# A change to a kernel

A Trainium2 kernel in Tile. Each change is traced through the code before it is run; then its result is given, and at the end why.

## The inputs

From the reference program:

~~~python
D_MODEL = 1024
BATCH = 1
SEQ = 1024
DEPTH = 1
DEC_BATCH = 1
DEC_SEQ = 32
PAST_LEN = 512
CHUNK = 64
WINDOW = 128
N_HEADS = 8
N_KV_HEADS = 2
HEAD_DIM = 64
ATT_W = N_HEADS * HEAD_DIM
KV_W = N_KV_HEADS * HEAD_DIM
CONV_W = 512
CONV_K = 3
X_HEADS = 4
X_HEAD_DIM = 128
X_W = X_HEADS * X_HEAD_DIM
N_MEM = 256
N_BRANCH = 3
EPS = 1e-6
SPLIT_SIZES = (ATT_W, KV_W, KV_W, ATT_W, CONV_W, CONV_W, CONV_W, CONV_W, X_W, X_W, N_BRANCH * D_MODEL)
IN_W = sum(SPLIT_SIZES)
SPLIT_POINTS = tuple(int(p) for p in np.cumsum(SPLIT_SIZES)[:-1])
kernel_name = 'hybrid_swa_sink_shortconv_memxattn_stream_step'
_drawn_inputs = setup_inputs
def setup_inputs(seed: int = 0) -> dict:
    key = jax.random.key(seed)
    ks = jax.random.split(key, 24)
    f32 = jnp.float32
    win = min(WINDOW, PAST_LEN)
    nrm = lambda k, shape, s: (jax.random.normal(k, shape, f32) * s).astype(f32)
    return {
        'x_prompt': nrm(ks[0], (BATCH, SEQ, D_MODEL), 1.0),
        'x_sample': nrm(ks[1], (DEC_BATCH, DEC_SEQ, D_MODEL), 1.0),
        'cache_attn_k': nrm(ks[2], (DEPTH, DEC_BATCH, win, N_KV_HEADS, HEAD_DIM), 1.0),
        'cache_attn_v': nrm(ks[3], (DEPTH, DEC_BATCH, win, N_KV_HEADS, HEAD_DIM), 1.0),
        'cache_conv': nrm(ks[4], (DEPTH, DEC_BATCH, CONV_K - 1, CONV_W), 1.0),
        'cache_mem_k': nrm(ks[5], (DEPTH, DEC_BATCH, N_MEM, X_HEADS, X_HEAD_DIM), 1.0),
        'cache_mem_v': nrm(ks[6], (DEPTH, DEC_BATCH, N_MEM, X_HEADS, X_HEAD_DIM), 1.0),
        'mem_prompt': nrm(ks[7], (BATCH, N_MEM, D_MODEL), 1.0),
        'norm_g': 1.0 + nrm(ks[8], (DEPTH, D_MODEL), 0.02),
        'w_in': nrm(ks[9], (DEPTH, D_MODEL, IN_W), D_MODEL ** -0.5),
        'attn_sink': nrm(ks[10], (DEPTH, N_HEADS), 0.5),
        'w_pa': nrm(ks[11], (DEPTH, ATT_W, D_MODEL), ATT_W ** -0.5),
        'conv_w': nrm(ks[12], (DEPTH, CONV_K, CONV_W), CONV_K ** -0.5),
        'conv_b': nrm(ks[13], (DEPTH, CONV_W), 0.01),
        'w_pb': nrm(ks[14], (DEPTH, CONV_W, D_MODEL), CONV_W ** -0.5),
        'mem_norm_g': 1.0 + nrm(ks[15], (DEPTH, D_MODEL), 0.02),
        'w_mk': nrm(ks[16], (DEPTH, D_MODEL, X_W), D_MODEL ** -0.5),
        'w_mv': nrm(ks[17], (DEPTH, D_MODEL, X_W), D_MODEL ** -0.5),
        'w_px': nrm(ks[18], (DEPTH, X_W, D_MODEL), X_W ** -0.5),
        'w_out': nrm(ks[19], (DEPTH, D_MODEL, D_MODEL), D_MODEL ** -0.5),
        'final_g': 1.0 + nrm(ks[20], (D_MODEL,), 0.02),
    }
def setup_inputs(seed=0):
    import zlib
    import numpy as np
    out = dict(_drawn_inputs(seed))
    spreads = {}
    factors = {'attn_sink': 8.0,
     'conv_b': 8.0,
     'mem_norm_g': 8.174,
     'final_g': 8.72,
     'cache_attn_k': 2.996}
    for name, (base, spread) in spreads.items():
        noise = np.random.default_rng([zlib.crc32(name.encode()), seed]).standard_normal(out[name].shape)
        drawn = base * np.exp(spread * noise) if base else spread * noise
        out[name] = __import__('jax').numpy.asarray(drawn.astype(out[name].dtype))
    for name, factor in factors.items():
        out[name] = (out[name] * factor).astype(out[name].dtype)
    return out
~~~

## The kernel

This version passes the check below. Parts that the changes do not touch are left out, as marked.

~~~python
import numpy as np
import concourse.bass as bass
import concourse.tile as tile
from concourse import mybir
F32 = mybir.dt.float32
F32R = mybir.dt.float32r
AF = mybir.ActivationFunctionType
ALU = mybir.AluOpType
AX = mybir.AxisListType
PSUM = bass.MemoryType.PSUM
DRAM = bass.MemoryType.DRAM
D = 1024
NP = 1024
NS = 32
NT = NP + NS
H = 264
CH = 352
NCH = 3
EPS = 1e-6
BIG = 1e30
XS = 128.0 ** -0.5
T_K, T_V, T_Q, T_GA, T_XQ, T_GX = 0, 1, 2, 6, 10, 14
T_CC, T_HH, T_BB, T_GB, T_MG = 18, 22, 26, 30, 34
C_G, C_MG, C_HALF, C_ONE, C_NSL, C_FG, C_IDENT, C_W = 0, 8, 16, 17, 18, 20, 28, 156
B11, T2, B21, T1, T3, B22, T4 = range(7)
def stream_kernel(tc, A, O):
# ... lines 27 to 29 left out
    with ExitStack() as ctx:
        sb = ctx.enter_context(tc.tile_pool(name="sb", bufs=1))
        sm = ctx.enter_context(tc.tile_pool(name="sm", bufs=2))
        dr = ctx.enter_context(tc.tile_pool(name="dr", bufs=1, space=DRAM))
        pp = ctx.enter_context(tc.tile_pool(name="pp", bufs=1, space=PSUM))
        pq = ctx.enter_context(tc.tile_pool(name="pq", bufs=4, space=PSUM))
        def move(out, in_):
            out, in_ = (x.bitcast(F32) if x.dtype == F32R else x for x in (out, in_))
            sp.dma_start(out=out, in_=in_)
        def dram(name, shape, dt=F32):
            return dr.tile(shape, dt, name=name, tag=name)
        Qd, XQd = dram("Qd", [4, 2, 128, NT], F32R), dram("XQd", [4, 2, 128, NT], F32R)
        Kd, Vd = dram("Kd", [2, 128, NT], F32R), dram("Vd", [9, 128, 2, 128], F32R)
# ... lines 43 to 46 left out
        def half(tag, name, dt=F32, bufs=2, shape=(128, 528)):
            return sb.tile(list(shape), dt, name=name, tag=tag, bufs=bufs)
        def s2_tile(name, shape=(128, 528), dt=F32):
            return half("s2", name, dt, 3, shape)
        turns = [0]
        def bank2(name, i=None):
            if i is None:
                i = turns[0] = 1 - turns[0]
            return pp.tile([128, 2, 512], F32, name=name, tag=f"P{i}")
        def bank(name, shape=(128, 512)):
            return pq.tile(list(shape), F32, name=name, tag="Q")
        def xslot(i, name, dt=F32, n=NT):
            return sb.tile([128, n], dt, name=name, tag=f"X{i}")
        cst = sb.tile([128, C_W], F32, name="cst")
# ... lines 61 to 70 left out
        def sub_lo(eng, lo, x, hi):
            eng.tensor_tensor(out=lo, in0=x, in1=hi.bitcast(F32), op=ALU.subtract)
        def mm3(out, lh, ll, rh, rl, first, last, free=False):
            pe.matmul(out, lh, rh, start=first, stop=False, skip_group_check=free)
            pe.matmul(out, lh, rl, start=False, stop=False, skip_group_check=free)
            pe.matmul(out, ll, rh, start=False, stop=last, skip_group_check=free)
        def raw_load(src, name, width=512):
            r = sb.tile([128, width], F32, name=name, tag="raw", bufs=5)
            move(out=r, in_=src)
            return r
        lon = [0]
        def w_pair(src, name, eng=None):
            n = src.shape[1]
            hi = sb.tile([128, n], F32R, name=f"wh{name}", tag="whi", bufs=4)
            lo = sb.tile([128, n], F32R, name=f"wl{name}", tag="wlo", bufs=4)
            act.copy(hi, src)
            sub_lo(eng or pool, lo, src, hi)
            return hi, lo
        class Weights:
            def __init__(self, nm, pieces, comb=None, engs=None):
                self.nm, self.pieces, self.raws, self.eng, self.engs = nm, pieces, None, comb or pool, engs or [pool] * 7
            def load(self):
                if self.raws is None:
                    self.raws = [raw_load(p, f"r{self.nm}_{i}") for i, p in enumerate(self.pieces)]
            def comb(self, i, a, b, op):
                s = sb.tile([128, 512], F32, name=f"S{i}_{self.nm}", tag="S", bufs=3)
                self.eng.tensor_tensor(out=s, in0=a, in1=b, op=op)
                return s
# ... lines 99 to 117 left out
        jobs, made, at = [], [], [0]
        def pair(ahead=2):
            i = at[0]
            at[0] += 1
            while len(made) < min(i + 1 + ahead, len(jobs)):
                w, j = jobs[len(made)]
                made.append(w.make(j))
                n = len(made) + 4
                if n < len(jobs):
                    jobs[n][0].load()
            return made[i]
        XA = [[[None, None] for _ in range(7)] for _ in range(2)]
        def quad(t, s, cs):
            if len(cs) == 2:
                return t[:, s * 528:(s + 1) * 528].rearrange("p (c h) -> p c h", c=2)
            return t[:, s * H:(s + 1) * H]
        def pv(ps, cs):
            return ps[:, :, :H] if len(cs) == 2 else ps[:, 0, :H]
        def flat(t, cs):
            return t[:, 0:528].rearrange("p (c h) -> p c h", c=2) if len(cs) == 2 else t[:, 0:H]
        def product(ps, cs, j, w, first, last):
            for i, c in enumerate(cs):
                for k in range(4):
                    kc = slice(k * 128, (k + 1) * 128)
                    mm3(ps[:, i, :H], w[0][:, kc], w[1][:, kc], XA[c][j][0][k], XA[c][j][1][k],
                        first and k == 0, last and k == 3, True)
        late, now = [], [0]
        def defer(n, fn):
            late.append((now[0] + n, fn))
        def step(st):
            st()
            now[0] += 1
            due = [x for x in late if x[0] <= now[0]]
            late[:] = [x for x in late if x[0] > now[0]]
            for _, fn in due:
                fn()
        gn = [0]
        def group(nm, cs, out_tile, c11, done):
            st = {}
            gn[0] += 1
            one_ = gn[0] % 2
            turns[0] = one_
            def acc(nm_, i):
                if len(cs) == 1 and nm_ in ("pa", "pc"):
                    return bank(f"{nm_}{nm}", (128, 1, 512))
                return bank2(f"{nm_}{nm}", i)
            def total(tile, s, ps, first):
                q = quad(st[tile], s, cs)
                dve.tensor_tensor(out=q, in0=pv(ps, cs), in1=flat(st["u2"], cs) if first else q, op=ALU.add)
            def s0():
                st["a"], st["b"] = out_tile(0), out_tile(1)
                st["pa"] = acc("pa", one_)
                product(st["pa"], cs, B11, pair(), True, True)
                st["u2"] = half("u2", f"u2{nm}")
                act.copy(flat(st["u2"], cs), pv(st["pa"], cs))
            def s1():
                p = acc("pb", 1 - one_)
                product(p, cs, T2, pair(), True, True)
                u = flat(st["u2"], cs)
                dve.tensor_tensor(out=u, in0=pv(p, cs), in1=u, op=ALU.add)
            def s2():
                product(st["pa"], cs, B21, pair(), False, True)
                c11(quad(st["a"], 0, cs), pv(st["pa"], cs))
            def s3():
                st["pc"] = acc("pc", 1 - one_)
                product(st["pc"], cs, T1, pair(), True, True)
                total("b", 1, st["pc"], True)
            def s4():
                st["pd"] = acc("pd", one_)
                product(st["pd"], cs, T3, pair(), True, True)
                total("b", 1, st["pd"], False)
            def s5():
                product(st["pc"], cs, B22, pair(), False, True)
                total("a", 1, st["pc"], True)
                done(0, st["a"])
            def s6():
                product(st["pd"], cs, T4, pair(), False, True)
                total("b", 0, st["pd"], True)
                done(1, st["b"])
            return [s0, s1, s2, s3, s4, s5, s6]
        def o_tile(nm):
            return lambda i: sb.tile([128, NT], F32, name=f"o{nm}_{i}", tag="O", bufs=4)
        def in_pieces(fa, fb):
            return [A["w_in"][x] for x in (2 * fa, 2 * fb, 2 * fb + 1, 2 * fa + 1)]
        c0, c1, both = (0,), (1,), (0, 1)
        def tanh_half(out, x):
            act.activation(out, x, AF.Tanh, scale=0.5)
        def one_plus(out, t, x):
            dve.scalar_tensor_tensor(out=out, in0=t, scalar=1.0, in1=x, op0=ALU.add, op1=ALU.mult)
        def split_out(dst, x, scale, nm, n):
            hi = half("pth", f"eh{nm}", F32R)[:, :n]
            lo = half("ptl", f"el{nm}", F32R)[:, :n]
            act.activation(hi, x, AF.Copy, scale=scale)
            dve.scalar_tensor_tensor(out=lo, in0=x, scalar=scale, in1=hi.bitcast(F32), op0=ALU.mult, op1=ALU.subtract)
            move(out=dst(0), in_=hi)
            move(out=dst(1), in_=lo)
        def q_group(nm, t, dst, scale):
            def done(i, o):
                for s in range(2):
                    sl = slice(s * 528, (s + 1) * 528)
                    split_out(lambda l: dst[t + i, l][:, sl], o[:, sl], scale, f"{nm}{i}{s}", 528)
            return group(nm, both, o_tile(nm), act.copy, done)
        def gate_group(nm, t, dst):
            def done(i, o):
                for s in range(2):
                    x = o[:, s * 528:(s + 1) * 528]
                    g = s2_tile(f"g{nm}{i}{s}")
                    tanh_half(g, x)
                    one_plus(x, g, x)
                move(out=dst[t + i], in_=o)
            return group(nm, both, o_tile(nm), act.copy, done)
        CV = {}
        def conv_in_group(f):
            def tap(acc, n, dst, src):
                dve.scalar_tensor_tensor(out=acc[:, dst], in0=src, scalar=cw[:, f, n:n + 1], in1=acc[:, dst],
                                         op0=ALU.mult, op1=ALU.add)
            def taps(u, acc):
                for a, b in ((0, NP), (NP, NT)):
                    for n, d in ((1, 1), (0, 2)):
                        tap(acc, n, slice(a + d, b), u[:, a:b - d])
                tap(acc, 0, slice(NP, NP + 2), cw[:, f, 4:6])
                tap(acc, 1, slice(NP, NP + 1), cw[:, f, 5:6])
            def done(i, o):
                if i == 0:
                    CV["cc"] = o
                    return
                u, acc = CV["cc"], o
                dve.tensor_tensor(out=u, in0=u, in1=o, op=ALU.mult)
                pool.tensor_copy(nco[:, f, 0:2], u[:, NP - 2:NP])
                pool.tensor_copy(nco[:, f, 2:4], u[:, NT - 2:NT])
                CV["acc"] = acc
                defer(1, lambda: act.activation(acc, u, AF.Identity, scale=cw[:, f, 2:3], bias=cw[:, f, 3:4]))
                defer(2, lambda: taps(u, acc))
            return group(f"ch{f}", both, o_tile(f"ch{f}"), act.copy, done)
        def conv_out_group(f):
            def done(i, o):
                acc = CV["acc"]
                if i == 0:
                    pool.tensor_tensor(out=acc, in0=acc, in1=o, op=ALU.mult)
                    return
                for s in range(2):
                    sl = slice(s * 528, (s + 1) * 528)
                    g = s2_tile(f"gb{f}{s}")
                    tanh_half(g, o[:, sl])
                    one_plus(o[:, sl], g, o[:, sl])
                    pool.tensor_tensor(out=o[:, sl], in0=o[:, sl], in1=acc[:, sl], op=ALU.mult)
                move(out=BOd[f], in_=o)
            return group(f"bg{f}", both, o_tile(f"bg{f}"), act.copy, done)
        def mg_group(nm, t):
            def done(i, o):
                x = o[:, 528:] if i == 0 else o
                tanh_half(x, x)
                move(out=MGd[t + i], in_=o)
            return group(nm, both, o_tile(nm), tanh_half, done)
        def q_direct(nm, t):
            for i in range(2):
                w = [w_pair(raw_load(A["w_in"][2 * (T_Q + t + i) + h], f"r{nm}{i}{h}"), f"{nm}{i}{h}", dve)
                     for h in range(2)]
                for c in range(2):
                    ps = bank2(f"pd{nm}{c}{i}")
                    for s in range(2):
                        for kh in range(2):
                            hi, lo = w[kh]
                            for k in range(4):
                                kc = slice(k * 128, (k + 1) * 128)
                                xh, xl = (x[k] for x in XD[c, kh, s])
                                mm3(ps[:, s, :H], hi[:, kc], lo[:, kc], xh, xl, kh + k == 0, kh == 1 and k == 3)
                    hi, lo = (half(tag, f"{tag}{nm}{c}{i}", F32R).rearrange("p (s h) -> p s h", s=2)
                              for tag in ("pth", "ptl"))
                    act.activation(hi, ps[:, :, :H], AF.Copy, scale=0.125)
                    dve.scalar_tensor_tensor(out=lo, in0=ps[:, :, :H], scalar=0.125, in1=hi.bitcast(F32), op0=ALU.mult,
                                             op1=ALU.subtract)
                    for l, x in enumerate((hi, lo)):
                        move(out=Qd[t + i, l].rearrange("p (s c h) -> p s c h", s=2, c=2)[:, :, c], in_=x)
                    yield
        def kv_group(nm, f2):
            w = [w_pair(raw_load(A["w_in"][2 * f + h], f"rkv{f}{h}"), f"kv{f}{h}", dve) for f in f2 for h in range(2)]
            o = [o_tile(nm)(i) for i in range(2)]
            for c in range(2):
                for i in range(2):
                    ps = bank2(f"pd{nm}{c}{i}")
                    for s in range(2):
                        for kh in range(2):
                            hi, lo = w[2 * i + kh]
                            for k in range(4):
                                kc = slice(k * 128, (k + 1) * 128)
                                xh, xl = (x[k] for x in XD[c, kh, s])
                                mm3(ps[:, s, :H], hi[:, kc], lo[:, kc], xh, xl, kh + k == 0, kh == 1 and k == 3)
                    act.copy(o[i].rearrange("p (s c h) -> p s c h", s=2, c=2)[:, :, c], ps[:, :, :H])
                if c == 0:
                    yield
            yield
            move(out=O["attn_k"], in_=o[0][:, 896:1056])
            move(out=O["attn_v"], in_=o[1][:, 896:1056])
            for s in range(2):
                sl = slice(s * 528, (s + 1) * 528)
                split_out(lambda l: Kd[l][:, sl], o[0][:, sl], 1.0, f"{nm}{s}", 528)
                yield
            for j in range(3):
                tiles = [4 * j + i for i in range(4)] if j < 2 else [8]
                n, m = (128, 4) if j < 2 else (NS, 1)
                ps = bank(f"vt{j}").rearrange("p (a b) -> p a b", a=4)
                for i, tt in enumerate(tiles):
                    pe.transpose(ps[:n, i, :], o[1][:, tt * 128:tt * 128 + n], ident)
                hi = half("pth", f"vh{j}", F32R)[:, :512].rearrange("p (a b) -> p a b", a=4)
                lo = half("ptl", f"vl{j}", F32R)[:, :512].rearrange("p (a b) -> p a b", a=4)
                act.copy(hi[:n, :m], ps[:n, :m])
                sub_lo(dve, lo[:n, :m], ps[:n, :m], hi[:n, :m])
                for l, x in enumerate((hi, lo)):
                    move(out=Vd[tiles[0]:tiles[0] + m, :n, l].rearrange("a p d -> p a d"), in_=x[:n, :m])
                yield
        def column_rstd(parts, cols, w, nm):
            ps = bank(f"cs{nm}")
            for j in range(cols):
                for i, a in enumerate(parts):
                    pe.matmul(ps[:w, 2 * j:2 * j + 2], a[:, j * w:(j + 1) * w], one.broadcast_to([128, 2]),
                              start=i == 0, stop=i == len(parts) - 1)
            va = sm.tile([128, 6], F32, name=f"va{nm}", tag="va")
            pv_ = ps[:w, :2 * cols].rearrange("p (j t) -> p j t", t=2)
            dve.tensor_scalar(out=va[:w, :cols].unsqueeze(2), in0=pv_[:, :, 0:1], scalar1=1.0 / D, scalar2=EPS,
                              op0=ALU.mult, op1=ALU.add)
            rs = sm.tile([128, 6], F32, name=f"rs{nm}", tag="rs", bufs=3)
            pool.tensor_tensor(out=rs[:w, :cols], in0=va[:w, :cols], in1=nhalf[:w].broadcast_to([w, cols]), op=ALU.pow)
            return rs
        def spread(out, rs, j, w):
            pe.matmul(out, rs[:w, j:j + 1].broadcast_to([w, 128]), ident[:w, :w], start=True, stop=True)
        def r_chunk(parts, nm):
            rs = column_rstd(parts, 6, 88, nm)
            ps = bank2(f"rp{nm}")
            for j in range(6):
                spread(ps[:, j // 3, (j % 3) * 88:(j % 3 + 1) * 88], rs, j, 88)
            r = half("u2", f"R{nm}")
            act.copy(r.rearrange("p (s h) -> p s h", s=2), ps[:, :, :H])
            return r
        def slot(c, j, l):
            return 14 * c + 2 * j + l
        XR = {}
        def x_load(c, kp, tag):
            t = xslot(tag, f"xr{c}_{kp}")
            move(out=t, in_=A["xT"][c, kp])
            XR.setdefault(c, []).append(t)
        def xk(c, k):
            return XR[c][k // 2][:, (k % 2) * 528:(k % 2 + 1) * 528]
        def x_squares(c):
            tot = None
            for k in range(8):
                s = half("gt", f"sq{c}_{k}", F32, 3)
                act.activation(s, xk(c, k), AF.Square)
                if tot is None:
                    tot = s
                else:
                    dve.tensor_tensor(out=tot, in0=tot, in1=s, op=ALU.add)
            return tot
        def x_norm(c, R):
            for k in range(8):
                dve.scalar_tensor_tensor(out=xk(c, k), in0=xk(c, k), scalar=cst[:, C_G + k:C_G + k + 1], in1=R,
                                         op0=ALU.mult, op1=ALU.mult)
        def xb(c, kh, s, kk):
            return XR[c][2 * kh + kk].rearrange("p (k s h) -> p k s h", k=2, s=2)[:, :, s]
        def operand(c, j, tiles=None):
            hi, lo = tiles or [xslot(slot(c, j, l), f"x{'hl'[l]}{c}_{j}", F32R) for l in range(2)]
            if tiles is None:
                XA[c][j] = [[t[:, k * H:(k + 1) * H] for k in range(4)] for t in (hi, lo)]
            return hi, lo
        XD = {}
        def put(op, kk, src):
            hi, lo = (t[:, kk * 528:(kk + 1) * 528].rearrange("p (k h) -> p k h", k=2) for t in op)
            act.copy(hi, src)
            sub_lo(dve, lo, src, hi)
        def x_blocks(c, b12):
            ops = {}
            for kh, s, j in ((0, 0, B11), (0, 1, None), (1, 0, B21), (1, 1, B22)):
                ops[kh, s] = op = operand(c, j, b12 if j is None else None)
                XD[c, kh, s] = [[t[:, k * H:(k + 1) * H] for k in range(4)] for t in op]
            for kh in range(2):
                for kk in range(2):
                    for s in range(2):
                        put(ops[kh, s], kk, xb(c, kh, s, kk))
        def x_sums(c):
            def comb(out, a, b):
                dve.tensor_tensor(out=out, in0=a, in1=b, op=ALU.subtract)
            def pieces(tag):
                return [half(tag, f"{tag}t{c}{kk}").rearrange("p (k h) -> p k h", k=2) for kk in range(2)]
# ... lines 401 to 414 left out
            for kk in range(2):
                put(t4, kk, u[kk])
        MT, MS, mps = [], {}, {}
        def mem_load(i):
            t = half(("qh", "kw", "vw", "ao")[i], f"memt{i}")[:, :512]
            move(out=t, in_=A["memT"][:, i * 512:(i + 1) * 512])
            MT.append(t)
        def mem_scale(i):
            s = s2_tile(f"msq{i}")[:, :512]
            act.activation(s, MT[i], AF.Square)
            if i == 0:
                MS["acc"] = s
            else:
                dve.tensor_tensor(out=MS["acc"], in0=MS["acc"], in1=s, op=ALU.add)
            for k in range(2):
                v = MT[i][:, k * 256:(k + 1) * 256]
                g = cst[:, C_MG + 2 * i + k:C_MG + 2 * i + k + 1]
                act.activation(v, v, AF.Copy, scale=g)
        def mt(k):
            return MT[k // 2][:, (k % 2) * 256:(k % 2 + 1) * 256]
        def mv_step(k, w):
            if k == 0:
                for m in range(2):
                    mps[m] = bank(f"mvp{m}")
            for m in range(2):
                pe.matmul(mps[m], mt(k)[:, m * 128:(m + 1) * 128], w, start=k == 0, stop=k == 7)
        def mem_w(src, name, tag, bufs):
            t = sb.tile([128, 528 if tag in ("qh", "kw", "vw", "ao") else 512], F32, name=name, tag=tag, bufs=bufs)[:, :512]
            move(out=t, in_=src)
            return t
        def mem_rstd():
            MS["rs"] = rs = column_rstd([MS["acc"][:, :256], MS["acc"][:, 256:]], 2, 128, "m")
            ps = bank("rpm")
            for m in range(2):
                spread(ps[:, m * 128:(m + 1) * 128], rs, m, 128)
            MS["rm"] = rm = s2_tile("rm")[:, :256]
            act.copy(rm, ps[:, :256])
        def mv_out():
            for m in range(2):
                mo = s2_tile(f"mvo{m}")[:, :512]
                act.activation(mo, mps[m], AF.Copy, scale=MS["rs"][:, m:m + 1])
                move(out=O["mem_v"][m], in_=mo)
                hi = half("pth", f"mvh{m}", F32R)[:, :512]
                lo = half("ptl", f"mvl{m}", F32R)[:, :512]
                act.copy(hi, mo)
                sub_lo(dve, lo, mo, hi)
                for l, x in enumerate((hi, lo)):
                    move(out=MVd[:, :, m, l].rearrange("h p d -> p h d"),
                         in_=x.rearrange("p (h d) -> p h d", h=4))
        def mk_step(f):
            w = wmk[2 * f:2 * f + 2]
            if f % 2 == 0:
                mps["k", f // 2] = bank(f"mkp{f}")
            ps = mps["k", f // 2][:, (f % 2) * 256:(f % 2 + 1) * 256]
            for k in range(8):
                cs = slice((k % 4) * 128, (k % 4 + 1) * 128)
                pe.matmul(ps, w[k // 4][:, cs], mt(k), start=k == 0, stop=k == 7, skip_group_check=True)
        def mk_out():
            for g in range(2):
                mo = s2_tile(f"mko{g}")[:, :512]
                mv_, rm = mo.rearrange("p (f n) -> p f n", f=2), MS["rm"].unsqueeze(1).broadcast_to([128, 2, 256])
                dve.tensor_tensor(out=mv_, in0=mps["k", g].rearrange("p (f n) -> p f n", f=2), in1=rm, op=ALU.mult)
                move(out=O["mem_k"][2 * g:2 * g + 2].rearrange("f p n -> p f n"), in_=mv_)
                hi = half("pth", f"mkh{g}", F32R)[:, :512]
                lo = half("ptl", f"mkl{g}", F32R)[:, :512]
                act.copy(hi, mo)
                sub_lo(dve, lo, mo, hi)
                for l, x in enumerate((hi, lo)):
                    move(out=MKd[2 * g:2 * g + 2, :, l].rearrange("f p n -> p f n"),
                         in_=x.rearrange("p (f n) -> p f n", f=2))
        def softmax(s2v, src, n, w, cols, nmx, scale, den):
            for j in range(cols):
                act.activation(s2v[:n, j, :w], src[:n, j, :w], AF.Exp, bias=nmx[:n, j:j + 1], scale=scale,
                               accum_out=den[:n, j:j + 1])
        def normalise(s2v, n, w, cols, rd):
            for j in range(cols):
                act.activation(s2v[:n, j, :w], s2v[:n, j, :w], AF.Copy, scale=rd[:n, j:j + 1])
        def split_pt(ps, nm, n, p=128):
            h = half("pth", f"pth{nm}", F32R)
            l = half("ptl", f"ptl{nm}", F32R)
            act.copy(h[:p, n], ps[:p, n])
            sub_lo(dve, l[:p, n], ps[:p, n], h[:p, n])
            return h, l
        def sink_column(s2v, w, skt):
            act.copy(s2v[:, :, w:w + 1], skt.unsqueeze(2))
        def sink_norm(s2v, n, w, nm):
            mx = sm.tile([128, 4], F32, name=f"mx{nm}", tag="mx", bufs=3)
            dve.tensor_reduce(out=mx[:n, :2], in_=s2v[:n, :2, :w + 1], axis=AX.X, op=ALU.max, negate=True)
            den = sm.tile([128, 4], F32, name=f"den{nm}", tag="den", bufs=3)
            softmax(s2v, s2v, n, w + 1, 2, mx, 1.0, den)
            rd = sm.tile([128, 4], F32, name=f"rd{nm}", tag="rd", bufs=3)
            dve.reciprocal(rd[:n, :2], den[:n, :2])
            normalise(s2v, n, w, 2, rd)
        def cross_softmax(Sv, s2v, n, cols, nm):
            mx = sm.tile([128, 4], F32, name=f"mx{nm}", tag="mx", bufs=3)
            dve.tensor_reduce(out=mx[:n, :cols], in_=Sv[:n, :cols], axis=AX.X, op=ALU.max, negate=True)
            dve.tensor_scalar(out=mx[:n, :cols], in0=mx[:n, :cols], scalar1=XS, scalar2=None, op0=ALU.mult)
            den = sm.tile([128, 4], F32, name=f"den{nm}", tag="den", bufs=3)
            softmax(s2v, Sv, n, 256, cols, mx, XS, den)
            rd = sm.tile([128, 4], F32, name=f"rd{nm}", tag="rd", bufs=3)
            dve.reciprocal(rd[:n, :cols], den[:n, :cols])
            normalise(s2v, n, 256, cols, rd)
        C = {}
        KV, QT = {}, {}
        class Window:
            def __init__(self, b, t):
                self.b, self.t, self.nm = b, t, f"w{b}_{t}"
# ... lines 522 to 540 left out
            def scores(self):
# ... lines 542 to 545 left out
                S = [bank(f"S{nm}_{kv}") for kv in range(2)]
# ... lines 547 to 556 left out
            def turn(self):
                ps = bank(f"pt{self.nm}").rearrange("p (a k q) -> p a k q", a=2, k=2)
                self.m = self.w // 128
                for a in range(self.m):
                    for kv in range(2):
                        pe.transpose(ps[:, a, kv], self.s2[:, kv, a * 128:(a + 1) * 128], ident)
                self.p = split_pt(ps.rearrange("p a k q -> p (a k q)"), self.nm, slice(0, self.m * 256))
# ... lines 564 to 577 left out
        class WindowSample:
# ... lines 579 to 597 left out
            def scores(self):
                S = [bank(f"Ss{kv}") for kv in range(2)]
                qv = self.q.rearrange("p l t n -> p l (t n)")
                for kv in range(2):
                    r = slice(kv * 64, (kv + 1) * 64)
                    mm3(S[kv][:, :160], qv[r, 0], qv[r, 1], self.k[r, 0], self.k[r, 1], True, True)
                self.s2 = s2 = s2_tile("ss").rearrange("p (k j) -> p k j", k=2)
                sink_column(s2, 160, C["sks"])
                for kv in range(2):
                    dve.scalar_tensor_tensor(out=s2[:, kv, :160], in0=self.dist, scalar=nsl[:, kv:kv + 1],
                                             in1=S[kv][:, :160], op0=ALU.mult, op1=ALU.add)
                sink_norm(s2, 128, 160, "ws")
            def turn(self):
                ps = bank("pts")
                for kv in range(2):
                    pe.transpose(ps[:, kv * 128:(kv + 1) * 128], self.s2[:, kv, 0:128], ident)
                for kv in range(2):
                    pe.transpose(ps[:NS, 256 + kv * 128:256 + (kv + 1) * 128], self.s2[:, kv, 128:160], ident)
                h = half("pth", "pths", F32R)
                l = half("ptl", "ptls", F32R)
                for n, c in ((128, slice(0, 256)), (NS, slice(256, 512))):
                    act.copy(h[:n, c], ps[:n, c])
                    sub_lo(dve, l[:n, c], ps[:n, c], h[:n, c])
                self.p = h, l
            def out(self):
                h, l = self.p
                o = bank("os")
                mm3(o[:, :256], self.v[:, 0, 0], self.v[:, 0, 1], h[:, :256], l[:, :256], True, False)
                mm3(o[:, :256], self.v[:NS, 1, 0], self.v[:NS, 1, 1], h[:NS, 256:512], l[:NS, 256:512], False, True)
                for kv in range(2):
                    r = slice(kv * 64, (kv + 1) * 64)
                    ov = o[r, kv * 128:(kv + 1) * 128].rearrange("p (t q) -> p t q", t=4)
                    dve.tensor_tensor(out=self.ao[r], in0=ov, in1=self.ga[r], op=ALU.mult)
                move(out=AOd[:, :, NP:NT].rearrange("t p n -> p t n"), in_=self.ao)
        MKV = {}
        class Cross:
            def __init__(self, h, u):
                self.h, self.u, self.nm = h, u, f"x{h}_{u}"
# ... lines 636 to 649 left out
            def scores(self):
                mk = MKV[self.h][0]
                S = bank(f"S{self.nm}").rearrange("p (c j) -> p c j", c=2)
                for i in range(2):
                    qs = slice(i * 128, (i + 1) * 128)
                    mm3(S[:, i], self.q[:, 0, qs], self.q[:, 1, qs], mk[:, 0], mk[:, 1], True, True)
                self.s2 = s2_tile(f"s{self.nm}")[:, :512].rearrange("p (c j) -> p c j", c=2)
                cross_softmax(S, self.s2, 128, 2, self.nm)
            def turn(self):
                ps = bank(f"pt{self.nm}")
                for m in range(2):
                    for i in range(2):
                        c = (2 * m + i) * 128
                        pe.transpose(ps[:, c:c + 128], self.s2[:, i, m * 128:(m + 1) * 128], ident)
                self.p = split_pt(ps, self.nm, slice(0, 512))
            def out(self):
                mv = MKV[self.h][1]
                o = bank(f"o{self.nm}")[:, :256]
                for m in range(2):
                    c = slice(m * 256, (m + 1) * 256)
                    mm3(o, mv[:, m, 0], mv[:, m, 1], self.p[0][:, c], self.p[1][:, c], m == 0, m == 1)
                dve.tensor_tensor(out=self.ao, in0=o, in1=self.g, op=ALU.mult)
                move(out=XOd[self.h, :, self.ts], in_=self.ao)
        class CrossSample:
            def __init__(self, g):
                self.g, self.nm = g, f"xs{g}"
            def load(self):
# ... lines 677 to 679 left out
                for l in range(2):
                    move(out=self.q[:, l], in_=XQd[hs, l, :, ts].rearrange("h p n -> p h n"))
                self.gx = half("gt", f"g{self.nm}", F32, 3)[:, :256][:, :64].rearrange("p (h n) -> p h n", h=2)
                move(out=self.gx, in_=GXd[hs, :, ts].rearrange("h p n -> p h n"))
                self.ao = half("ao", f"xo{self.nm}")[:, :64].rearrange("p (h n) -> p h n", h=2)
# ... lines 685 to 694 left out
            def scores(self):
                S = bank(f"S{self.nm}").rearrange("p (c j) -> p c j", c=2)
                for h in range(2):
                    c = slice(h * 256, (h + 1) * 256)
                    mm3(S[:NS, h], self.q[:, 0, h], self.q[:, 1, h], self.mk[0][:, c], self.mk[1][:, c], True, True)
                self.s2 = s2_tile(f"s{self.nm}")[:, :512].rearrange("p (c j) -> p c j", c=2)
                cross_softmax(S, self.s2, NS, 2, self.nm)
            def turn(self):
                ps = bank(f"pt{self.nm}")
                for m in range(2):
                    for h in range(2):
                        c = (m * 2 + h) * NS
                        pe.transpose(ps[:, c:c + NS], self.s2[:NS, h, m * 128:(m + 1) * 128], ident[:NS, :NS])
                self.p = split_pt(ps, self.nm, slice(0, 4 * NS))
            def out(self):
                o = bank(f"o{self.nm}")[:, :64].rearrange("p (h n) -> p h n", h=2)
                for m in range(2):
                    for a, b in ((0, 0), (0, 1), (1, 0)):
                        for h in range(2):
                            cs = slice((m * 2 + h) * NS, (m * 2 + h + 1) * NS)
                            hs = slice(m * 256 + h * 128, m * 256 + (h + 1) * 128)
                            pe.matmul(o[:, h], self.mv[a][:, hs], self.p[b][:, cs],
                                      start=(m == 0 and a + b == 0 and h == 0), stop=(m == 1 and a == 1 and h == 1))
                dve.tensor_tensor(out=self.ao, in0=o, in1=self.gx, op=ALU.mult)
                move(out=XOd[2 * self.g:2 * self.g + 2, :, NP:NT].rearrange("h p n -> p h n"), in_=self.ao)
        G = []
        def add(nm, fa, fb, steps):
            w = Weights(nm, in_pieces(fa, fb))
            jobs.extend((w, j) for j in range(7))
            G.append(steps)
        cw = sb.tile([128, 4, 6], F32, name="cw")
        nco = sb.tile([128, 4, 4], F32, name="nco")
        add("q2", T_Q + 2, T_Q + 3, q_group("q2", 2, Qd, 0.125))
        for t in (0, 2):
            add(f"ga{t}", T_GA + t, T_GA + t + 1, gate_group(f"ga{t}", t, GAd))
        n_first = len(G)
        for t in (0, 2):
            add(f"xq{t}", T_XQ + t, T_XQ + t + 1, q_group(f"x{t}", t, XQd, 1.0))
        for t in (0, 2):
            add(f"gx{t}", T_GX + t, T_GX + t + 1, gate_group(f"gx{t}", t, GXd))
        for f in range(4):
            add(f"ch{f}", T_CC + f, T_HH + f, conv_in_group(f))
            add(f"bg{f}", T_BB + f, T_GB + f, conv_out_group(f))
        for t in range(0, 24, 2):
            add(f"mg{t}", T_MG + t, T_MG + t + 1, mg_group(f"mg{t}", t))
        move(out=cst, in_=A["consts"])
        wmv = []
        for i in range(4):
            mem_load(i)
            for k in (2 * i, 2 * i + 1):
                wmv.append(mem_w(A["w_mv"][k], f"rmv{k}", ("whi", "wlo")[k // 4], 4))
                if 0 < k < 5:
                    x_load(0, k - 1, slot(1, (T1, T2)[(k - 1) // 2], (k - 1) % 2))
        for k in range(4):
            x_load(1, k, slot(1, (T4, T3)[k // 2], k % 2))
        wmk = [mem_w(A["w_mk"][k], f"rmk{k}", *(("S", 3), ("qh", 2), ("kw", 2), ("vw", 2), ("ao", 2), ("raw", 5))[max(k - 2, 0)])
               for k in range(8)]
        for i in range(4):
            mem_scale(i)
            for k in (2 * i, 2 * i + 1):
                mv_step(k, wmv[k])
        sq = [x_squares(c) for c in range(2)]
        R0 = r_chunk([sq[0]], "x0")
        mk_step(0)
        x_norm(0, R0)
        mem_rstd()
        mk_step(1)
        R1 = r_chunk([sq[1]], "x1")
        x_blocks(0, [xslot(slot(0, T4, l), f"b12{l}", F32R) for l in range(2)])
        kv = kv_group("kv", (T_K, T_V))
        mk_step(2)
        mk_step(3)
        x_norm(1, R1)
        mk_out()
        next(kv)
        mv_out()
        x_blocks(1, [sb.tile([128, NT], F32R, name=f"b12c1{l}", tag="O", bufs=4) for l in range(2)])
        next(kv)
        x_sums(0)
        qd = q_direct("q0", 0)
        next(qd)
        x_sums(1)
        for _ in range(3):
            next(qd)
            next(kv, None)
        C["dist"] = sb.tile([128, 256], F32, name="dist")
        move(out=C["dist"], in_=A["dists"][:, :256])
        sk = sb.tile([128, 10], F32, name="sk")
        move(out=sk, in_=A["sinks"])
        move(out=cw, in_=A["convc"])
        C["skp"], C["sks"] = sk[:, 0:8].rearrange("p (t k) -> p t k", t=4), sk[:, 8:10]
        for i in range(n_first):
            for n, st in enumerate(G[i]):
                step(st)
                if i == 0:
                    next(kv, None)
        win = [Window(b, t) for b in range(8) for t in range(4)]
        units = win + [WindowSample()] + [Cross(h, u) for h in range(4) for u in range(4)] + [CrossSample(0), CrossSample(1)]
# ... lines 793 to 795 left out
        end = events[-1][0] + 1
        for i, st in enumerate(steps):
            step(st)
            while events and events[0][0] * (len(steps) - 8) <= i * end:
# ... lines 800 to 802 left out
        SRC = AOd, BOd, XOd
        BR = {(0, 0): (0, 1, 14, 15), (0, 2): (2, 3, 16, 17), (0, 1): (4, 5, 18, 19),
              (1, 0): (8, 9, 22, 23), (1, 2): (10, 11, 24, 25), (1, 1): (12, 13, 26, 27)}
        ZX = 6, 7, 20, 21
        RAW = "qh", "kw", "vw", "ao", "pth", "ptl"
        def branch(c, br):
            t = [[xslot(BR[c, br][2 * l + kp], f"br{c}{br}{l}{kp}", F32R) for kp in range(2)] for l in range(2)]
            for k in range(4):
                r = half(RAW[(4 * (3 * c + br) + k) % 6], f"bw{c}{br}{k}")
                move(out=r.rearrange("p (s h) -> p s h", s=2),
                     in_=SRC[br][k].rearrange("p (s c h) -> p s c h", s=2, c=2)[:, :, c])
                hi, lo = (t[l][k // 2][:, (k % 2) * 528:(k % 2 + 1) * 528] for l in range(2))
                act.activation(hi, r, AF.Copy, scale=0.25)
                dve.scalar_tensor_tensor(out=lo, in0=r, scalar=0.25, in1=hi.bitcast(F32), op0=ALU.mult,
                                         op1=ALU.subtract)
            return t
# ... lines 819 to 823 left out
        def piece(i):
            for n in range(i, min(i + 5, len(pieces))):
                if n not in praw:
                    praw[n] = raw_load(pieces[n], f"rp{n}")
                    if n < 48:
                        c, br, f = yseq[n]
                        ysg[n] = sg = half("gt", f"sg{n}", F32, 3) if n % 2 else s2_tile(f"sg{n}")
                        move(out=sg.rearrange("p (s h) -> p s h", s=2),
                             in_=MGd[8 * br + f].rearrange("p (s c h) -> p s c h", s=2, c=2)[:, :, c])
# ... lines 833 to 837 left out
        def z_tile(c, f):
            if (c, f // 2) not in ZS:
                nm = f"z{c}_{f // 2}"
                ZS[c, f // 2] = sb.tile([128, NT], F32, name=nm, tag="O", bufs=4) if c else xslot(ZX[f // 2], nm)
            return ZS[c, f // 2][:, (f % 2) * 528:(f % 2 + 1) * 528]
        def z_split(c, f):
            if f % 2 == 0:
                home = (BR[c, 0] + BR[c, 2])[f:f + 2]
                ZO[c, f // 2] = [xslot(home[l], f"zo{c}{f}{l}", F32R) for l in range(2)]
            hi, lo = (t[:, (f % 2) * 528:(f % 2 + 1) * 528] for t in ZO[c, f // 2])
            z = z_tile(c, f)
            act.copy(hi, z)
            sub_lo(dve, lo, z, hi)
        def y_tile(i, bt):
            c, br, f = yseq[i]
            wh, wl = piece(i)
            ps = bank2(f"y{i}")
            for s in range(2):
                for k in range(4):
# ... lines 857 to 861 left out
            if br == 0:
                one_plus(zv, sv, pv_)
            else:
                one_plus(pv_, sv, pv_)
                dve.tensor_tensor(out=zv, in0=pv_, in1=zv, op=ALU.add)
# ... lines 867 to 870 left out
        ahead = {0: (0, 2), 6: (0, 1), 14: (1, 0), 22: (1, 2), 30: (1, 1)}
        for i, (c, br, f) in enumerate(yseq):
            if i in ahead:
                bt[ahead[i]] = branch(*ahead[i])
            y_tile(i, bt[c, br])
        RT, SQ = {}, {}
        def result(c, g):
            return RT[c, g // 2][:, (g % 2) * 528:(g % 2 + 1) * 528]
        def residual(c):
            for p in range(4):
                RT[c, p] = t = xslot(BR[c, 1][p], f"res{c}{p}")
                move(out=t, in_=A["xT"][c, p])
        def out_tile(n):
            c, s, f = oseq[n]
            w = [piece(48 + 2 * n + h) for h in range(2)]
            ss = range(2) if s is None else (s,)
            ps = bank2(f"wo{n}") if s is None else bank(f"wo{n}", (128, 1, 512))
            for i, s_ in enumerate(ss):
                for k in range(8):
                    kc = slice((k % 4) * 128, (k % 4 + 1) * 128)
                    ts = slice((k % 2) * 528 + s_ * H, (k % 2) * 528 + (s_ + 1) * H)
                    zh, zl = (t[:, ts] for t in ZO[c, k // 2])
                    mm3(ps[:, i, :H], w[k // 4][0][:, kc], w[k // 4][1][:, kc], zh, zl, k == 0, k == 7)
            sl = slice(ss[0] * H, (ss[-1] + 1) * H)
            r = result(c, f)[:, sl]
            rv = r.rearrange("p (s h) -> p s h", h=H)
            dve.tensor_tensor(out=rv, in0=ps[:, :, :H], in1=rv, op=ALU.add)
            q = s2_tile(f"rsq{n}")[:, :len(ss) * H]
            act.activation(q, r, AF.Square)
            if f:
                dve.tensor_tensor(out=q, in0=q, in1=SQ[c, s], op=ALU.add)
            SQ[c, s] = q
            if f in (0, 2, 4):
                act.activation(r, r, AF.Copy, scale=cst[:, C_FG + f:C_FG + f + 1])
        def finish(c, s):
            nm = f"o{c}{s}"
            q = SQ[0, None][:, s * H:(s + 1) * H] if c == 0 else SQ[c, s]
            rs = column_rstd([q], 3, 88, nm)
            ps = bank(f"rp{nm}")[:, :H]
            for j in range(3):
                spread(ps[:, j * 88:(j + 1) * 88], rs, j, 88)
            R = half("u2", f"R{nm}")[:, :H]
            act.copy(R, ps)
            for g in range(8):
                r = result(c, g)[:, s * H:(s + 1) * H]
                if g in (0, 2, 4):
                    pool.tensor_tensor(out=r, in0=r, in1=R, op=ALU.mult)
                else:
                    dve.scalar_tensor_tensor(out=r, in0=r, scalar=cst[:, C_FG + g:C_FG + g + 1], in1=ps, op0=ALU.mult,
                                             op1=ALU.mult)
                move(out=O["yT"][c, g][:, s * H:(s + 1) * H], in_=r)
        residual(0)
        residual(1)
        for n in range(len(oseq)):
            out_tile(n)
            if n in (9, 10):
                finish(0, n - 9)
            if n == 17:
                finish(1, 0)
        finish(1, 1)
def _tiles(w):
    k, n = w.shape[0] // 128, w.shape[1] // 128
    return w.reshape(k, 128, n, 128).transpose(2, 1, 0, 3)
def _halves(w):
    return _tiles(w).reshape(-1, 128, 2, 512).transpose(0, 2, 1, 3).reshape(-1, 128, 512)
def _w_in(w_in, heads):
    q, k, v, ga, bb, cc, hh, gb, xq, gx, mg = np.split(
        w_in, [512, 640, 768, 1280, 1792, 2304, 2816, 3328, 3840, 4352], axis=1)
    return _halves(np.concatenate([k, v, q[:, heads], ga[:, heads], xq, gx, cc, hh, bb, gb, mg], axis=1))
def _consts(x):
    c = np.zeros((128, C_W), np.float32)
    c[:, C_IDENT:C_IDENT + 128] = np.eye(128)
    for kv in range(2):
        c[:, C_NSL + kv] = -(2.0 ** -(kv * 4 + np.arange(128) // 32 + 1.0))
    c[:, C_HALF] = -0.5
    c[:, C_ONE] = 1.0
    c[:, C_G:C_G + 8] = x["norm_g"][0].reshape(8, 128).T
    c[:, C_MG:C_MG + 8] = x["mem_norm_g"][0].reshape(8, 128).T
    c[:, C_FG:C_FG + 8] = x["final_g"].reshape(8, 128).T
    return c
def _dists():
    c = np.zeros((128, 416), np.float32)
    i, j = np.arange(128)[:, None], np.arange(256)[None, :]
    d = np.abs(i + 128 - j).astype(np.float32)
    lo = 64 * (i // 64)
    c[:, 0:256] = np.where((j >= lo) & (j < lo + 192), d, np.float32(BIG))
    c[:, 256:416] = np.abs(i % 32 + 128 - np.arange(160)[None, :])
    return c
# ... lines 959 to 981 left out
_OUTS = {"yT": (2, 8, 128, 528), "attn_k": (128, 160), "attn_v": (128, 160), "conv": (128, 4, 4),
         "mem_k": (4, 128, 256), "mem_v": (2, 128, 512)}
def kernel(**inputs):
    import concourse.bacc as bacc
    from concourse.bass_utils import run_bass_kernel_spmd
    arrays = _layout({n: np.asarray(v) for n, v in inputs.items()})
    nc = bacc.Bacc("TRN2", target_bir_lowering=False, num_devices=1)
    A = {n: nc.dram_tensor(f"in_{n}", v.shape, mybir.dt.from_np(v.dtype), kind="ExternalInput").ap()
         for n, v in arrays.items()}
    O = {n: nc.dram_tensor(f"out_{n}", s, F32, kind="ExternalOutput").ap() for n, s in _OUTS.items()}
# ... lines 992 to 995 left out
    def kv(t, lo, hi):
        return np.ascontiguousarray(t[:, lo:hi].T).reshape(1, 1, hi - lo, 2, 64)
    def cv(lo):
        return np.ascontiguousarray(o["conv"][:, :, lo:lo + 2].transpose(2, 1, 0)).reshape(1, 1, 2, 512)
# ... lines 1000 to 1005 left out
~~~

## The check

Each version is built for the chip and then run in the instruction-level simulator with its race detector on. The run must end, and the outputs must be finite and agree with the reference within bounds. A version can fail by a data race, a semaphore race, a deadlock, NaN or inf, wrong values, a read of memory that it has not written, or a refusal by the build. The simulator fills memory that was never written with NaN and refuses most reads of bytes that still belong to an earlier tile. Tile gives a tile its slot at its first write; tiles of one tag take their slots in the order in which the code first writes them, while other ready work may be reordered; a deadlock over slots is found when the kernel is built. The race detector takes semaphore waits and drains, with what follows from them, as order. Queue order serves between TensorE's matmuls and transposes, except in the row-tile case below; on another engine it does not order a compute instruction's write after an earlier compute instruction's read, whatever the distance. It also counts as data races, when nothing orders them, two engines on one PSUM bank and 32-partition quadrant, reads included; two matmuls from different row tiles of one tiling mode into one bank and quadrant; and two Pool instructions in which different Q7 cores both read or both write the same 16 partitions, the cores being counted from each operand's start partition. A wait on an engine's compute instruction covers its earlier compute instructions. Most reads of SBUF or PSUM bytes last written under another tensor's name are refused, padding included.

## Change 1, to the kernel above

~~~diff
--- before.py
+++ after.py
@@ -204,9 +204,8 @@
             act.activation(out, x, AF.Tanh, scale=0.5)
         def one_plus(out, t, x):
             dve.scalar_tensor_tensor(out=out, in0=t, scalar=1.0, in1=x, op0=ALU.add, op1=ALU.mult)
-        def split_out(dst, x, scale, nm, n):
-            hi = half("pth", f"eh{nm}", F32R)[:, :n]
-            lo = half("ptl", f"el{nm}", F32R)[:, :n]
+        def split_out(dst, x, scale, nm, n, tags=(("pth", 2), ("ptl", 2))):
+            hi, lo = (half(tag, f"e{l}{nm}", F32R, bufs)[:, :n] for l, (tag, bufs) in enumerate(tags))
             act.activation(hi, x, AF.Copy, scale=scale)
             dve.scalar_tensor_tensor(out=lo, in0=x, scalar=scale, in1=hi.bitcast(F32), op0=ALU.mult, op1=ALU.subtract)
             move(out=dst(0), in_=hi)
@@ -282,8 +281,8 @@
                                 kc = slice(k * 128, (k + 1) * 128)
                                 xh, xl = (x[k] for x in XD[c, kh, s])
                                 mm3(ps[:, s, :H], hi[:, kc], lo[:, kc], xh, xl, kh + k == 0, kh == 1 and k == 3)
-                    hi, lo = (half(tag, f"{tag}{nm}{c}{i}", F32R).rearrange("p (s h) -> p s h", s=2)
-                              for tag in ("pth", "ptl"))
+                    hi, lo = (half(tag, f"q{l}{nm}{c}{i}", F32R, 3 if tag == "gt" else 2).rearrange(
+                        "p (s h) -> p s h", s=2) for l, tag in enumerate(("gt", "gt") if c else ("pth", "ptl")))
                     act.activation(hi, ps[:, :, :H], AF.Copy, scale=0.125)
                     dve.scalar_tensor_tensor(out=lo, in0=ps[:, :, :H], scalar=0.125, in1=hi.bitcast(F32), op0=ALU.mult,
                                              op1=ALU.subtract)
@@ -311,7 +310,7 @@
             move(out=O["attn_v"], in_=o[1][:, 896:1056])
             for s in range(2):
                 sl = slice(s * 528, (s + 1) * 528)
-                split_out(lambda l: Kd[l][:, sl], o[0][:, sl], 1.0, f"{nm}{s}", 528)
+                split_out(lambda l: Kd[l][:, sl], o[0][:, sl], 1.0, f"{nm}{s}", 528, (("s2", 3), ("u2", 2)))
                 yield
             for j in range(3):
                 tiles = [4 * j + i for i in range(4)] if j < 2 else [8]
@@ -319,8 +318,8 @@
                 ps = bank(f"vt{j}").rearrange("p (a b) -> p a b", a=4)
                 for i, tt in enumerate(tiles):
                     pe.transpose(ps[:n, i, :], o[1][:, tt * 128:tt * 128 + n], ident)
-                hi = half("pth", f"vh{j}", F32R)[:, :512].rearrange("p (a b) -> p a b", a=4)
-                lo = half("ptl", f"vl{j}", F32R)[:, :512].rearrange("p (a b) -> p a b", a=4)
+                hi = half("s2", f"vh{j}", F32R, 3)[:, :512].rearrange("p (a b) -> p a b", a=4)
+                lo = half("s2", f"vl{j}", F32R, 3)[:, :512].rearrange("p (a b) -> p a b", a=4)
                 act.copy(hi[:n, :m], ps[:n, :m])
                 sub_lo(dve, lo[:n, :m], ps[:n, :m], hi[:n, :m])
                 for l, x in enumerate((hi, lo)):
@@ -341,8 +340,7 @@
             return rs
         def spread(out, rs, j, w):
             pe.matmul(out, rs[:w, j:j + 1].broadcast_to([w, 128]), ident[:w, :w], start=True, stop=True)
-        def r_chunk(parts, nm):
-            rs = column_rstd(parts, 6, 88, nm)
+        def r_chunk(rs, nm):
             ps = bank2(f"rp{nm}")
             for j in range(6):
                 spread(ps[:, j // 3, (j % 3) * 88:(j % 3 + 1) * 88], rs, j, 88)
@@ -442,8 +440,8 @@
             t = sb.tile([128, 528 if tag in ("qh", "kw", "vw", "ao") else 512], F32, name=name, tag=tag, bufs=bufs)[:, :512]
             move(out=t, in_=src)
             return t
-        def mem_rstd():
-            MS["rs"] = rs = column_rstd([MS["acc"][:, :256], MS["acc"][:, 256:]], 2, 128, "m")
+        def mem_spread():
+            rs = MS["rs"]
             ps = bank("rpm")
             for m in range(2):
                 spread(ps[:, m * 128:(m + 1) * 128], rs, m, 128)
@@ -739,8 +737,10 @@
             add(f"mg{t}", T_MG + t, T_MG + t + 1, mg_group(f"mg{t}", t))
         move(out=cst, in_=A["consts"])
         wmv = []
+        mem_load(0)
         for i in range(4):
-            mem_load(i)
+            if i < 3:
+                mem_load(i + 1)
             for k in (2 * i, 2 * i + 1):
                 wmv.append(mem_w(A["w_mv"][k], f"rmv{k}", ("whi", "wlo")[k // 4], 4))
                 if 0 < k < 5:
@@ -754,17 +754,20 @@
             for k in (2 * i, 2 * i + 1):
                 mv_step(k, wmv[k])
         sq = [x_squares(c) for c in range(2)]
-        R0 = r_chunk([sq[0]], "x0")
+        r0 = column_rstd([sq[0]], 6, 88, "x0")
+        MS["rs"] = column_rstd([MS["acc"][:, :256], MS["acc"][:, 256:]], 2, 128, "m")
         mk_step(0)
+        R0 = r_chunk(r0, "x0")
         x_norm(0, R0)
-        mem_rstd()
         mk_step(1)
-        R1 = r_chunk([sq[1]], "x1")
+        r1 = column_rstd([sq[1]], 6, 88, "x1")
         x_blocks(0, [xslot(slot(0, T4, l), f"b12{l}", F32R) for l in range(2)])
         kv = kv_group("kv", (T_K, T_V))
         mk_step(2)
         mk_step(3)
+        R1 = r_chunk(r1, "x1")
         x_norm(1, R1)
+        mem_spread()
         mk_out()
         next(kv)
         mv_out()
@@ -906,6 +909,7 @@
             nm = f"o{c}{s}"
             q = SQ[0, None][:, s * H:(s + 1) * H] if c == 0 else SQ[c, s]
             rs = column_rstd([q], 3, 88, nm)
+            yield
             ps = bank(f"rp{nm}")[:, :H]
             for j in range(3):
                 spread(ps[:, j * 88:(j + 1) * 88], rs, j, 88)
@@ -919,15 +923,19 @@
                     dve.scalar_tensor_tensor(out=r, in0=r, scalar=cst[:, C_FG + g:C_FG + g + 1], in1=ps, op0=ALU.mult,
                                              op1=ALU.mult)
                 move(out=O["yT"][c, g][:, s * H:(s + 1) * H], in_=r)
+            yield
         residual(0)
         residual(1)
         for n in range(len(oseq)):
             out_tile(n)
-            if n in (9, 10):
-                finish(0, n - 9)
-            if n == 17:
-                finish(1, 0)
-        finish(1, 1)
+            if n in (9, 17):
+                fin = [finish(n // 16, s) for s in range(2 - n // 16)]
+            if n in (9, 11, 17, 18):
+                for x in fin:
+                    next(x)
+        fin = finish(1, 1)
+        next(fin)
+        next(fin)
 def _tiles(w):
     k, n = w.shape[0] // 128, w.shape[1] // 128
     return w.reshape(k, 128, n, 128).transpose(2, 1, 0, 3)
~~~

### Trace

1. The hunks, in the diff's order.
- `split_out` takes `tags`; hi and lo come from `half(tag, ..., bufs)`, by default pth and ptl with 2 slots each.
- `q_direct` takes hi and lo from tag gt (3 slots) when c is 1, from pth/ptl when c is 0.
- `kv_group` puts the K split in s2 (hi) and u2 (lo).
- The V transposes put hi and lo both in s2.
- `r_chunk` receives `rs` instead of computing it.
- `mem_rstd` becomes `mem_spread`, which reads `MS["rs"]` and writes bank `rpm` (tag Q) and `rm` (tag s2).
- The `mem_load` calls run one trip ahead.
- The start sequence is reordered: `column_rstd` for x0, then for m, then `mk_step(0)`; `column_rstd` for x1 comes before `x_blocks(0)`; `r_chunk(r1)` and `mem_spread` come after `mk_step(3)`.
- `finish` becomes a generator with two yields, driven at n = 9, 11, 17, 18 and after the loop.

2. `split_out`, operands. `hi, lo = (half(...) for l, (tag, bufs) in enumerate(tags))` yields two tiles of 128 x 528 float32r. The slot counts passed, s2 3 and u2 2, match `s2_tile` and `half("u2", ...)`. The ACT write and the DVE write go to SBUF and the DMA reads both afterwards. Every byte of `[:, :528]` is written before it is read, so this closes.

3. `q_direct`, gt. The calls run (i0,c0), (i0,c1), (i1,c0), (i1,c1). The second takes two gt slots out of 3 and the fourth takes two more. Each pair is released after two DMAs to `Qd` that depend on nothing later. The earlier printed gt tiles are the squares: `sq[0]` is the running total of chunk 0 and is released by `column_rstd` x0, `sq[1]` by x1. Can the three gt slots jam in `x_squares(1)`? The total `sq[0]` holds one, chunk 1's total holds one, and its next square holds the third. `column_rstd` x0 needs a Q bank and a `va` tile, neither of which depends on gt, so the slots drain. Parts of `x_sums` are left out, so its tiles are not counted here.

4. `kv_group`, s2 and u2. The third `next(kv)` falls in the loop `for _ in range(3)`, after `x_sums(1)`. By code order `rm`, `mko0`, `mko1`, `mvo0` and `mvo1` precede it in s2, and R0 and R1 precede it in u2. The V split takes two s2 slots per trip out of three and releases them after its DMAs. Trip j = 2 writes only `[:n, :m]` with n = 32, m = 1, and reads `x[:n, :m]`, so no unwritten byte is read.

5. Small tiles. Tag `rs` has 3 slots. The order of first writes is x0, m, x1. x0 is read by `r_chunk(r0)`, m by `mem_spread` and `mv_out`, x1 by `r_chunk(r1)`: three live at most, three slots. Tag `va` has 2, each read at once by the Pool pow. This fits.

6. Tag Q, the question: do four banks suffice for the new order? `pq` has `bufs=4`, and `bank` always uses `tag="Q"`. The first writes in code order, before and after:
- before: mvp0, mvp1, csx0, mkp0, csm, rpm, csx1, mkp2.
- after: mvp0, mvp1, csx0, csm, mkp0, csx1, mkp2, rpm.
The two `mvp` banks are written in `mv_step` and read only in `mv_out`. `mkp0` (f = 0, 1) and `mkp2` (f = 2, 3) are read only in `mk_out`. The `cs` banks end at the DVE read into `va`.

7. Running the old order by slots: mvp0 in 0, mvp1 in 1, csx0 in 2, mkp0 in 3, then csm, rpm, csx1 and mkp2 pass through slot 2 one after another. rpm ends at `act.copy(rm, ps[:, :256])`, whose `rm` is the next s2 tile after the squares. No holder depends on a later one.

8. Running the new order: mvp0 in 0, mvp1 in 1, csx0 in 2, csm in 3. csx0 ends and mkp0 takes slot 2 (or 3). csm ends and csx1 takes the other. csx1 ends at its `va` read and mkp2 takes that slot. Now mvp0, mvp1, mkp0 and mkp2 hold all four. The next first write in Q is the `spread` into `bank("rpm")`, which needs one of the four released.

9. Can mkp0 or mkp2 be released first? Its only reader is `dve.tensor_tensor(out=mv_, in0=mps["k", g]..., in1=rm, ...)` in `mk_out`. `rm = MS["rm"]` is written by `act.copy(rm, ps[:, :256])` from rpm. So this release waits on rpm.

10. Can mvp0 or mvp1 be released first, since reordering of ready work is possible? The reader is `act.activation(mo, mps[m], AF.Copy, scale=MS["rs"][:, m:m + 1])` in `mv_out`. Its inputs are ready without rpm. Its output is `mo = s2_tile(f"mvo{m}")`, whose first write is this instruction. In tag s2 the code order is msq0 to msq3, rm, mko0, mko1, mvo0, mvo1. Tiles of one tag are first written in that order, so mvo0 must follow rm, and mko0 and mko1, which also read rm. rm needs rpm, so this release waits on rpm as well.

11. Is there any other way out? Tag P banks are a separate tag and do not lend slots, and `R0`, `R1` and `kv_group` use `bank2` only. The Trainium skill gives 8 PSUM banks of 2 KiB per partition; two P tags of two banks and four Q slots use all eight. None of the lines involved is left out: `mv_step`, `mk_step`, `mk_out`, `mv_out`, `mem_spread`, `column_rstd` and the start sequence are all printed. The wait closes on itself: rpm waits for a Q slot, every Q slot's release waits for rm, and rm waits for rpm.

12. `mem_load` ahead: each of the four tiles goes to its own tag (qh, kw, vw, ao) with 2 slots, and the second slot is for wmk. The order within each tag is unchanged.

13. `finish`: at n = 9, 9 // 16 = 0 gives `finish(0, 0)` and `finish(0, 1)`, both advanced to the first yield. At n = 11 both advance to the second. At n = 17, 17 // 16 = 1 gives `finish(1, 0)`, advanced there and at 18. The last one is advanced twice. No `next` runs past the second yield. Both chunk 0 `rs` tiles fit in the 3 slots.

14. Weighing: the operand and space changes show no fault. The Q order in steps 8 to 10 gives a cycle on every schedule, because both possible releases pass through `rm`. A slot cycle is found when the kernel is built, ahead of anything the simulator could report. The forecast is a deadlock over the PSUM slots of tag Q.

Verdict before the run: it deadlocks (chance of passing: 4 in 100).

### Result

The version deadlocked.

~~~text
DeadlockException: Deadlock detected!
Tile rpm_358 (needed by I-359, InstMatmult from kernel.py::342) is waiting for a slot of tag 'Q' of pool 'pq' (bufs=4); all of that tag's slots are held by mkp0_255, mkp2_324, mvp0_156, mvp1_157.
Tile xh0_6_679 (needed by I-681, InstTensorCopy from kernel.py::383) is waiting for a slot of tag 'X12' of pool 'sb' (bufs=1); all of that tag's slots are held by b120_300.
Tile S4_q2_1137 (needed by I-1138, InstTensorTensor from kernel.py::97) is waiting for a slot of tag 'S' of pool 'sb' (bufs=3); all of that tag's slots are held by S1_q2_1010, S2_q2_1012, S3_q2_1105.
Tile pdq001_863 (needed by I-864, InstMatmult from kernel.py::74) is waiting for a slot of tag 'P0' of pool 'pp' (bufs=1); all of that tag's slots are held by pdq000_697.
Tile rga0_3_1028 (needed by I-1029, InstDMACopy from kernel.py::38) is waiting for a slot of tag 'raw' of pool 'sb' (bufs=5); all of that tag's slots are held by rga0_0_1022, rga0_1_1024, rga0_2_1026, rq2_2_1002, rq2_3_1004.
Tile whq2_3_1068 (needed by I-1070, InstTensorCopy from kernel.py::86) is waiting for a slot of tag 'whi' of pool 'sb' (bufs=4); all of that tag's slots are held by whq010_853, whq011_859, whq2_1_1014, whq2_2_1018.
If the tiles on a line above must be live at the same time, raise bufs= for their tag or give some of them another tag.
  line 1000, in kernel: with tile.TileContext(nc) as tc:
~~~

## Trying a fix

Steps 8 to 10 found it: `rpm_358` is the tile refused a Q slot, and `mkp0_255`, `mkp2_324`, `mvp0_156`, `mvp1_157` are step 8's four holders. The repair must write `rpm` before `mk_step(2)` opens `mkp2`; moving `mem_spread()` there keeps the change's other reorderings.

~~~diff
--- before.py
+++ after.py
@@ -764,9 +764,9 @@
         x_blocks(0, [xslot(slot(0, T4, l), f"b12{l}", F32R) for l in range(2)])
         kv = kv_group("kv", (T_K, T_V))
+        mem_spread()
         mk_step(2)
         mk_step(3)
         R1 = r_chunk(r1, "x1")
         x_norm(1, R1)
-        mem_spread()
         mk_out()
         next(kv)
~~~

Q is now first written as mvp0, mvp1, csx0, csm, mkp0, csx1, rpm, mkp2. Only three long-lived banks precede rpm, and its copy into `rm` frees its slot for mkp2, so `mk_out` can proceed. The s2 order and the three `rs` tiles are unchanged. The remaining risk is a second fault hidden by the first: K's lo now shares u2, and `x_sums` is partly left out. The other listed waits look like consequences of the first, so a pass is likely. Chance of passing: 85 in 100.

The patched version passed the check.

The run confirms that the Q cycle is gone and that no second fault showed in the patched version, which was not run on a chip. The patch cures the fault by moving one call. It gives up part of the change: `mem_spread()` no longer comes after `mk_step(3)` and `x_norm(1, R1)`. The other hunks passed only together, so none is proven alone. The text before the run says that the repair must write `rpm` before `mk_step(2)` opens `mkp2`, which is too strict: by the printed code, `mv_out()` called before `mem_spread()` would put `mvo0` ahead of `rm` in s2 and so free an `mvp` bank for `rpm`. That was not run.

## Why change 1 failed

The rule that decides the case is stated by the check: tiles of one tag are first written in code order. It binds twice, in Q for the moved bank and in s2 for the reader that could otherwise have freed an `mvp` bank. Before the change `rpm` came before `csx1` and `mkp2`, and passed through the one Q slot that the long-lived banks left free.

On a chip. The build stops while the instructions are being ordered, so no program exists and nothing reaches a chip.

The trace in hindsight. Steps 8 to 10 decided it. Two steps are false in part. Step 7 says of the old order that "No holder depends on a later one", but there too `mkp0`, `mvp0` and `mvp1` wait for the later `rpm` through `rm`; the old order is free of a cycle because `rpm` has slot 2 to pass through. Step 11 says that "`R0`, `R1` and `kv_group` use `bank2` only", but `kv_group` also writes `bank(f"vt{j}")`, of tag Q, in its V transposes. Code order puts those after `rpm`, so the cycle stands. Step 3 left the tiles of `x_sums` uncounted because some of its lines are left out. The deadlock by itself does not settle the gt, s2 and u2 moves; the patched version keeps them and passed.

To carry over. When a tile's first write is moved later among tiles of one tag, list the tiles then holding that tag's slots and follow each one's readers back, through their inputs and through the slot order of their output tags, to see whether they need the moved tile.
